# A change to a kernel

A Trainium2 kernel in raw Bass. Each change is traced through the code before it is run; then its result is given, and at the end why.

## The inputs

From the reference program:

~~~python
D_MODEL = 1024
BATCH = 1
SEQ = 512
DEPTH = 2
DEC_BATCH = 8
DEC_SEQ = 1
PAST_LEN = 1024
PAGE_SIZE = 128
HEAD_DIM = 64
A_HEADS = 4
A_KV_HEADS = 2
IDX_HEADS = 4
IDX_DIM = 64
TOPK_MAX = 256
B_HEADS = 4
C_HEADS = 4
D_HEADS = 4
D_GROUPS = 2
D_STATE = 128
D_CONV = 4
D_FF = 2816
FFN_CONV = 3
N_BRANCH = 4
ROPE_THETA = 10000.0
Q_BLOCK = 128
CHUNK = 128
EPS = 1e-6
NEG = -1e30
A_Q = A_HEADS * HEAD_DIM
A_KV = A_KV_HEADS * HEAD_DIM
A_IQ = IDX_HEADS * IDX_DIM
B_W = B_HEADS * HEAD_DIM
C_W = C_HEADS * HEAD_DIM
D_W = D_HEADS * HEAD_DIM
D_BC = D_GROUPS * D_STATE
D_CONV_CH = D_W + 2 * D_BC
IN_SPLITS = (A_Q, A_KV, A_KV, A_IQ, IDX_DIM, IDX_HEADS, B_W, B_W, B_W, C_W, C_W, C_W, C_HEADS, C_HEADS, C_W, D_W, D_CONV_CH, D_HEADS, N_BRANCH * D_MODEL)
IN_W = sum(IN_SPLITS)
kernel_name = 'hybrid_dsa_stickbreak_mlstm_ssd_convffn_step'
f32 = jnp.float32
~~~

The reference program's inputs, by name, type and shape:

~~~text
x_prompt: float32 [1, 512, 1024]
x_sample: float32 [8, 1, 1024]
cache_a_k: float32 [2, 80, 128, 2, 64]
cache_a_v: float32 [2, 80, 128, 2, 64]
cache_a_kidx: float32 [2, 80, 128, 64]
cache_b_k: float32 [2, 80, 128, 4, 64]
cache_b_v: float32 [2, 80, 128, 4, 64]
state_c_C: float32 [2, 8, 4, 64, 64]
state_c_n: float32 [2, 8, 4, 64]
state_c_m: float32 [2, 8, 4]
state_d_conv: float32 [2, 8, 3, 768]
state_d_ssm: float32 [2, 8, 4, 64, 128]
state_ffn_conv: float32 [2, 8, 2, 5632]
page_table: int32 [8, 8]
norm_mix_pre: float32 [2, 1024]
norm_mix_post: float32 [2, 1024]
w_in: float32 [2, 1024, 7760]
c_b_i: float32 [2, 4]
c_b_f: float32 [2, 4]
c_norm: float32 [2, 256]
d_conv_w: float32 [2, 4, 768]
d_conv_b: float32 [2, 768]
d_dt_bias: float32 [2, 4]
d_A_log: float32 [2, 4]
d_D: float32 [2, 4]
d_norm: float32 [2, 256]
w_br_a: float32 [2, 256, 1024]
w_br_b: float32 [2, 256, 1024]
w_br_c: float32 [2, 256, 1024]
w_br_d: float32 [2, 256, 1024]
w_out: float32 [2, 1024, 1024]
norm_ffn_pre: float32 [2, 1024]
norm_ffn_post: float32 [2, 1024]
ffn_up: float32 [2, 1024, 5632]
ffn_conv_w: float32 [2, 3, 5632]
ffn_conv_b: float32 [2, 5632]
ffn_down: float32 [2, 2816, 1024]
~~~

## The kernel

This version passes the check below. Parts that the changes do not touch are left out, as marked.

~~~python
import concourse.bass as bass
from concourse import mybir
from contextlib import ExitStack
L = 2
NPR = 512
NSM = 8
TOK = NPR + NSM
HALF = TOK // 2
DM = 1024
KD = DM // 128
DFF = 2816
JF = DFF // 128
NT = NPR // 128
PAGES = 8
PAST = 1024
POOL = 80
HD = 64
TOPK_P = 128
TOPK_S = 256
RING = 4
SLOT = 8 * 128
NEG = -1e30
TAKEN = -3e38
EPS = 1e-6
AQ, AK, AV, IQ, SM, BQ, BK, BV, CQ, CK, CV, CO, DZ, XX, XB, XC = (
    0, 2, 3, 4, 6, 7, 9, 11, 13, 15, 17, 19, 21, 23, 25, 27)
NPROJ = 29
IKD = 29
NF = 31
MERGED = 23
T_SM, T_AV, T_BV, T_CK, T_CV, T_XX, T_XB = -1, 0, 1, 3, 5, 7, 9
TO_TM = [(SM, T_SM), (AV, T_AV), (BV, T_BV), (BV + 1, T_BV + 1), (CK, T_CK), (CK + 1, T_CK + 1),
         (CV, T_CV), (CV + 1, T_CV + 1), (XX, T_XX), (XX + 1, T_XX + 1), (XB, T_XB), (XB + 1, T_XB + 1)]
V_NPRE, V_NPOST, V_FPRE, V_FPOST, V_CN, V_DN, V_DCW, V_DCB = 0, 8, 16, 24, 32, 34, 36, 60
V_FCW, V_FCB, V_D, V_BI, V_BFD, V_AL, V_SBI, V_SBF, V_SBD, V_SAL = 66, 198, 242, 244, 248, 256, 260, 262, 264, 266
NV = 268
S_N, S_M, S_DC, S_FC = 0, 16, 32, 176
NST = 880
C_ID, C_ONE, C_TRI, C_NTRI, C_NONE, C_PERM, C_DUP1, C_DUP2, C_BLK = (128 * i for i in range(9))
C_SEL = 1152
C_SELP = C_SEL + 512
C_SELS = C_SEL
C_AIW = C_SELP + 256
C_EM = C_AIW + 32
C_EB = C_EM + 8
C_SGN = C_EB + 32
C_EPS = C_SGN + 8
C_COS = C_EPS + 1
C_SIN = C_COS + TOK
NC_ = C_SIN + TOK
OFF = [0, 512, 896, 1152]
TRI_W = 1280
K_REC, V_REC = 512, 384
UPS = PAGES // 2
NU = NSM * UPS
NSPLIT = NPROJ + 32 + 8 + 44 + 22
S_OUT, S_UP, S_DOWN = NPROJ + 32, NPROJ + 40, NPROJ + 84
HI_OF = [15, 16, 17, 18, 19, 20, 9, 10]
K_ORDER = [16, 17, 18, 19, 20] + list(range(16)) + [21]
DOWN_END = [(JF * d + JF - 1) // 8 for d in range(KD)]
CUT = 12
class Signal:
    def __init__(self, sem, per):
        self.sem, self.per, self.n = sem, per, 0
    def nth(self, l, k):
        return self.sem, l * self.per + k + 1
    def all(self, l):
        return self.sem, (l + 1) * self.per
def trunk_kernel(nc, x_in, pages, consts, vecs, states, c_state, d_state, k_c, v_c,
                 w_proj, w_gate, w_br, w_out, w_up, w_down,
                 y_out, ka_o, va_o, ki_o, kb_o, vb_o, pc_o, pn_o, pm_o, dconv_o, dconv_s_o, pssm_o,
# ... lines 72 to 74 left out
    ALU = mybir.AluOpType
    ACT = mybir.ActivationFunctionType
    AX = mybir.AxisListType.X
    ctx = ExitStack()
    with ctx:
        def sb(name, shape, dt=f32):
            return ctx.enter_context(nc.sbuf_tensor(name, shape, dt))
        signals = []
        def sig(name, per):
            s = Signal(ctx.enter_context(nc.semaphore(name)), per)
            signals.append((name, s))
            return s
        X = sb("X", [128, KD, TOK])
        XH = sb("XH", [128, KD, TOK], f32r)
        RB = sb("RB", [128, TOK])
        with nc.sbuf_tensor("FR", [128, NF, TOK], f32r) as FR:
            pass
        F = sb("F", [128, NF, TOK])
        with nc.sbuf_tensor("TM", [128, 11, NT, 128], f32) as TM:
            pass
        WH = sb("WH", [128, 2, SLOT], f32r)
        WL = sb("WL", [128, 2, SLOT], f32r)
        T = sb("T", [128, 11 * NT * 128 - 4 * SLOT])
        R = sb("R", [128, RING, SLOT])
        S = sb("S", [128, 5, TOK])
        with nc.sbuf_tensor("B1", [128, TRI_W], f32) as B1, nc.sbuf_tensor("B2", [128, TRI_W], f32) as B2, \
                nc.sbuf_tensor("B3", [128, TRI_W], f32) as B3:
            pass
        XL = sb("XL", [128, KD, TOK], f32r)
        K = sb("K", [128, NC_])
        V = sb("V", [128, L, NV])
        ST = sb("ST", [128, NST])
        CS = sb("CS", [128, 2, NSM, HD])
        HS = sb("HS", [128, 2, NSM, 128])
        PT = sb("PT", [1, NSM * PAGES], mybir.dt.int32)
        DO = sb("DO", [128, 6, 11])
        FO = sb("FO", [128, 2 * JF, 10])
        RT = sb("RT", [128, NT, 96])
        SMT = sb("SMT", [128, NT, 64])
        NEGA = sb("NEGA", [128, 8])
        SROW = sb("SROW", [128, 512])
        MR = sb("MR", [4, 512])
        ML = sb("ML", [4, 1])
        U4 = sb("U4", [128, 2, NT])
        VU = S[:, 4, 0:512].rearrange("p (v t d) -> p v t d", v=2, t=NT)
        PST = sb("PST", [128, 386])
        M8 = sb("M8", [128, 8])
        MX = sb("MX", [128, 16])
        QI = sb("QI", [64, NSM, 32])
        QA = sb("QA", [128, NSM, 32])
        QB = sb("QB", [128, 2, NSM, 32])
        IWW = sb("IWW", [32, 8])
        DG = sb("DG", [64, 32])
        PA = QB[:, :, :, :].rearrange("p c b h -> p (c b h)")
        SF = S[:, 0:2, :].rearrange("p a t -> p (a t)")
        STM = S[0:8, 2:4, 0:512].rearrange("p a (c d) -> p a c d", d=128)
        SS = sb("SS", [128, 24, 16])
        OS = sb("OS", [128, 32])
        PS = ctx.enter_context(nc.psum_tensor("PS", [128, 8, 512], f32))
        def kc(col, n=128, p0=0, p1=128):
            return K[p0:p1, col:col + n]
        def pair(b):
            return PS[:, b:b + 2, 0:HALF]
        def halves(ap):
            return ap.rearrange("p (a t) -> p a t", a=2)
        def bblock(i, first=0):
            bank, col = ((4, 0), (5, 0), (6, 0), (6, 256))[i]
            return PS[:, bank, col + first:col + NPR - 128 * i]
        PTR = (B3[:, 512:1024], S[:, 4, 0:512])
        ident = kc(C_ID)
# ... lines 145 to 147 left out
        pt_loaded = sig("page_table_loaded", 0)
        st_loaded = sig("states_loaded", 3 * 16)
        slot_full = [sig(f"slot{i}_full", 0) for i in range(RING)]
        tile_used = sig("tile_used", NPROJ + 2 * NU + 40 + 8 + 44 + 22)
        xt_ready = sig("normalised_ready", 16)
        xh_ready = sig("leading_part_ready", 16)
        xl_first = sig("first_chunks_rest_part_ready_again", 4)
        xl_again = sig("rest_part_ready_again", 4)
        w_hi = sig("weight_leading_part_ready", NSPLIT)
        w_lo = sig("weight_rest_part_ready", NSPLIT)
        mg_hi = sig("merged_leading_part_ready", KD)
        mg_lo = sig("merged_rest_part_ready", KD)
        hd_hi = sig("hidden_leading_part_ready", 2 * KD)
        hd_lo = sig("hidden_rest_part_ready", 2 * KD)
        sq_ready = sig("squares_ready", 32)
        sq_added = sig("squares_added", 16)
        sq_summed = sig("squares_summed_by_pe", 16)
        sum_ready = sig("sum_of_squares_ready", 2)
        root_ready = sig("root_ready", 4)
        norm_out = sig("norm_applied", 32)
        proj_out = sig("projection_copied", NPROJ)
        scaled = sig("queries_keys_scaled", 2)
        perm_done = sig("rotated_halves_ready", 7)
# ... lines 171 to 175 left out
        xbc_ready = sig("conv_activated", 6)
        tm_done = sig("transposed", 12)
        tm_ready = sig("token_major_ready", 12)
        sm_v = sig("gate_inputs_ready", 1)
        sm_ln = sig("gate_logs_ready", 2)
# ... lines 181 to 236 left out
        sx_sel = sig("sample_selection_ready", 1)
        sx_bc = sig("sample_selection_broadcast", 1)
# ... lines 239 to 245 left out
        sa_max = sig("sample_a_max", 1)
        sa_exp = sig("sample_a_exp", 1)
# ... lines 248 to 274 left out
        N_STORES = {0: 0}
# ... lines 276 to 279 left out
        FIRST = {"K": CUT, "V": NPROJ + NU, "gate": NPROJ + 2 * NU, "out": NPROJ + 2 * NU + 40,
                 "up": NPROJ + 2 * NU + 48, "down": NPROJ + 2 * NU + 92}
        full_at, at = [], [0] * RING
        for l in range(L):
            for n in range(tiles_per):
                cache = CUT <= n < CUT + NU or FIRST["V"] <= n < FIRST["gate"]
                at[(l * tiles_per + n) % RING] += 32 if cache else 16
                full_at.append(at[(l * tiles_per + n) % RING])
        def slot(l, n):
            return R[:, (l * tiles_per + n) % RING, :]
        def proj(c):
            return c if c < CUT else c + NU
        def tile_done(l, n):
            return tile_used.nth(l, n)
        SPLIT = ([proj(c) for c in range(NPROJ)] + [FIRST["gate"] + 5 * (q // 4) + q % 4 for q in range(32)]
                 + [FIRST["out"] + d for d in range(KD)] + [FIRST["up"] + j for j in range(2 * JF)]
                 + [FIRST["down"] + t for t in range(JF)])
        split_no = {n: m for m, n in enumerate(SPLIT)}
        def half(l, m):
            return (l * NSPLIT + m) % 2
        def full(l, n):
            m = l * tiles_per + n
            return slot_full[m % RING].sem, full_at[m]
        def by_act(u):
            return u >= RING and u % 2 == 1
        def cached(eng, l, n, u, rec, src):
            eng.wait_ge(tile_used.sem, l * tiles_per + n - RING + 1)
            for j in range(2):
                pg = eng.value_load(PT[0:1, 2 * u + j:2 * u + j + 1], min_val=0, max_val=POOL - 1)
                eng.dma_start(slot(l, n)[:, rec * j:rec * (j + 1)],
                              src[l, bass.ds(pg, 1)].rearrange("o p c -> (o p) c")).then_inc(full(l, n)[0], 16)
        block = ctx.enter_context(nc.Block())
        @block.sync
        def _(sp):
            sp.dma_start(PT[:, :], pages).then_inc(pt_loaded.sem, 16)
            for dst, src in ((X[:, :, :], x_in), (K[:, :], consts), (V[:, :, :], vecs)):
                sp.dma_start(dst, src).then_inc(loaded.sem, 16)
            sp.wait_ge(pt_loaded.sem, 16)
            def room(l, n):
                m = l * tiles_per + n
                if m >= RING:
                    sp.wait_ge(tile_used.sem, m - RING + 1)
            def tile(l, n, src, width):
                room(l, n)
                sp.dma_start(slot(l, n)[:, 0:width], src).then_inc(full(l, n)[0], 16)
            for l in range(L):
                if l:
# ... lines 327 to 353 left out
        def _(pe):
            pe.wait_ge(loaded.sem, 48)
            mm = nc.tensor.matmul
            def block_split(w, k, hi, lo, bank, first, last):
                for p, x in ((WH, hi), (WH, lo), (WL, hi)):
                    for a in range(2):
                        i = mm(PS[:, bank + a, 0:HALF], p[:, w, k * 128:(k + 1) * 128],
                               x[:, a * HALF:(a + 1) * HALF], start=first and p is WH and x is hi,
                               stop=last and p is WL)
                return i
            def dense_split(l, n, bank, chunk, before=lambda k: None):
                m = split_no[n]
                pe.wait_ge(*w_hi.nth(l, m))
                pe.wait_ge(*w_lo.nth(l, m))
                for k in range(KD):
                    before(k)
                    hi, lo = chunk(k)
                    i = block_split(half(l, m), k, hi, lo, bank, k == 0, k == KD - 1)
                i.then_inc(tile_used.sem, 1)
            def x_parts(k):
                return XH[:, k, :], XL[:, k, :]
            def normed(l, j):
                return lambda k: pe.wait_ge(*norm_out.nth(l, 8 * j + k))
            def norm_sum(l, j):
                pe.wait_ge(*sq_added.nth(l, 8 * (j // 2) + 7))
                for a in range(2):
                    i = mm(PS[:, 4 + a, 0:HALF], kc(C_ONE), S[:, 2, a * HALF:(a + 1) * HALF], start=True, stop=True)
                i.then_inc(sum_ready.sem, 1)
            def norm_sum_chunks(l, j):
                for k in range(KD):
                    pe.wait_ge(*sq_ready.nth(l, 8 * j + k))
                    for a in range(2):
                        i = mm(PS[:, 4 + a, 0:HALF], kc(C_ONE), S[:, k % 2, a * HALF:(a + 1) * HALF],
                               start=k == 0, stop=k == KD - 1)
                    i.then_inc(sq_summed.sem, 1)
            def finish(i, s):
                i.then_inc(s.sem, 1)
            def values(l, t, h):
                q0 = 64 * (h // 2)
                if t and h == 0:
                    pe.wait_ge(*a_out.nth(l, t - 1))
                pe.wait_ge(*at_trc.nth(l, 4 * t + h))
                for j in range(t + 1):
                    ins = mm(PS[q0:q0 + 64, 2, 128 * (h % 2):128 * (h % 2) + 128], TM[:, T_AV, j, q0:q0 + 64],
                             PTR[h % 2][:, 128 * j:128 * j + 128], start=j == 0, stop=j == t)
                finish(ins, at_pv)
# ... lines 400 to 415 left out
            for l in range(L):
                norm_sum_chunks(l, 0)
                def project(c):
                    if c >= 2:
                        pe.wait_ge(*proj_out.nth(l, c - 2))
                    dense_split(l, proj(c), 2 * (c % 2), x_parts, *[normed(l, 0)] * (c == 0))
# ... lines 422 to 442 left out
                for u in range(NU):
# ... lines 444 to 459 left out
                    for c in range(2):
                        ins = mm(PS[64:96, bank, col:col + 256], QB[:, c, b, :], rec[:, 1 + c],
                                 start=st and c == 0, stop=end and c == 1, skip_group_check=True)
                    ins.then_inc(tile_used.sem, 1)
                finish(mm(PS[0:32, 7, 0:8], K[64:68, C_AIW:C_AIW + 32], F[64:68, SM, NPR:TOK],
                          start=True, stop=True), sx_done)
                for c in range(CUT, NPROJ):
                    project(c)
                    if c == CUT:
                        pe.wait_ge(*sb_zc.nth(l, 0))
                        pe.wait_ge(*sx_iw.nth(l, 0))
                        mm(PS[0:8, 4, :], IWW[:, :], SF[0:32, 0:512], start=True, stop=True)
                        mm(PS[0:8, 5, :], IWW[:, :], SF[0:32, 512:1024], start=True, stop=True)
                        finish(mm(PS[0:8, 7, 0:1], IWW[:, :], SF[0:32, 1024:1025], start=True, stop=True), sx_done)
                    elif c == CUT + 1:
                        for j in range(PAGES):
                            ins = nc.tensor.transpose(PS[:, 6, 32 * j:32 * j + 32], SF[64:96, 128 * j:128 * j + 128],
                                                      K[64:96, C_ID + 64:C_ID + 96])
                        finish(ins, sb_zt)
                    elif c == CUT + 4:
                        pe.wait_ge(*sb_sp.nth(l, 0))
                        mm(PS[:, 7, 0:256], kc(C_NTRI), S[:, 2, 0:256], start=True, stop=False)
                        for k in range(1, PAGES):
                            ins = mm(PS[:, 7, 0:256 - 32 * k], kc(C_NONE), S[:, 2, 32 * k:256], start=False,
                                     stop=k == 7)
                        finish(ins, sb_ac)
                pe.wait_ge(*sx_sel.nth(l, 0))
                for bank, lo, hi in ((4, 0, 512), (5, 512, 1024), (7, 1024, 1025)):
                    ins = mm(PS[32:64, bank, 0:hi - lo], K[0:8, C_EB:C_EB + 32], T[0:8, lo:hi],
                             start=True, stop=True)
                finish(ins, sx_bc)
                pe.wait_ge(*sa_p.nth(l, 0))
                for j in range(PAGES):
                    nc.tensor.transpose(PS[:, 4, 32 * j:32 * j + 32], SF[32:64, 128 * j:128 * j + 128],
                                        K[32:64, C_ID + 32:C_ID + 64])
                finish(mm(PS[:, 7, 0:32], K[32:64, C_ONE:C_ONE + 128], DG[32:64, :], start=True, stop=True), sa_tr)
                pe.wait_ge(*sa_trc.nth(l, 0))
                pe.wait_ge(*sa_own.nth(l, 0))
                pe.wait_ge(*rope_done.nth(l, 5))
                for i, (src, dst) in enumerate(TO_TM):
                    if i >= 4:
                        pe.wait_ge(*tm_ready.nth(l, i - 4))
                    pe.wait_ge(*(xbc_ready.nth(l, src - XX) if src >= XX else proj_out.nth(l, src)))
                    if src == CK:
                        pe.wait_ge(*scaled.nth(l, 1))
                    for t in range(NT):
                        ins = nc.tensor.transpose(PS[:, 4 + i % 4, t * 128:(t + 1) * 128],
                                                  F[:, src, t * 128:(t + 1) * 128], ident)
                    finish(ins, tm_done)
                pe.wait_ge(*sm_cin.nth(l, 0))
                pe.wait_ge(*tm_ready.nth(l, 11))
                CIN = SMT[:, :, 16:24]
                mm(PS[:, 4, 0:32], kc(C_TRI), CIN, start=True, stop=False)
                for k in range(1, NT):
                    ins = mm(PS[:, 4, 8 * k:32], kc(C_ONE), SMT[:, 0:NT - k, 16:24], start=False, stop=k == NT - 1)
                finish(ins, sm_cum)
                pe.wait_ge(*sm_rt.nth(l, 0))
                for t in range(NT):
                    ins = nc.tensor.transpose(PS[0:96, 5, t * 128:(t + 1) * 128], RT[:, t, :], ident)
                finish(ins, sm_tr)
                pe.wait_ge(*xbc_ready.nth(l, 5))
                pe.wait_ge(*q_pad.nth(l, 0))
# ... lines 522 to 551 left out
                def broadcast(v):
                    if v:
                        pe.wait_ge(*ex_arg.nth(l, v - 1))
                    p0 = 0 if v < 4 else 32
                    col = C_SEL + 128 * (v % 4)
                    finish(mm(PS[:, 4, :], K[p0:p0 + 4, col:col + 128], SROW[p0:p0 + 4, :],
                              start=True, stop=True), bc_done)
                broadcast(0)
                for v in range(8):
                    h, c, r0 = v % 4, (v % 4) // 2, 64 * (v % 2)
                    E = (B1, B2)[v % 2]
# ... lines 563 to 639 left out
                    def logits(i, start):
                        return mm(bblock(i), F[r0:r0 + 64, BK + c, 128 * i:128 * i + 128],
                                  F[r0:r0 + 64, BQ + c, 128 * i:NPR], start=start, stop=True)
# ... lines 643 to 645 left out
                    def attend(h):
                        q0 = 64 * (h // 2)
                        finish(mm(PS[:, h % 2, 0:w], F[q0:q0 + 64, AQ + h % 2, 128 * t:128 * t + 128],
                                  F[q0:q0 + 64, AK, 0:w], start=True, stop=True), at_qk)
# ... lines 650 to 690 left out
                def again(k):
                    pe.wait_ge(*(xl_first.nth(l, k) if k < 4 else xl_again.nth(l, k - 4)))
# ... lines 693 to 710 left out
                def merged(k):
                    pe.wait_ge(*mg_hi.nth(l, k))
                    pe.wait_ge(*mg_lo.nth(l, k))
# ... lines 714 to 726 left out
                for d in range(KD):
# ... lines 728 to 730 left out
                        pe.wait_ge(*up_evac.nth(l, 2 * JF - 4 + d))
                    for k in range(JF):
                        t, e = divmod(JF * d + k, 8)
                        n = FIRST["down"] + t
                        m = S_DOWN + t
                        q, bank = K_ORDER[k], 2 * (d % 2)
                        if e == 0 or k == 0:
                            pe.wait_ge(*full(l, n))
                            pe.wait_ge(*w_hi.nth(l, m))
                            pe.wait_ge(*w_lo.nth(l, m))
                        if d == 0:
                            pe.wait_ge(*h_ready.nth(l, q))
                        if q < 2 * KD:
                            if d == 0:
                                pe.wait_ge(*hd_hi.nth(l, q))
                                pe.wait_ge(*hd_lo.nth(l, q))
                            ins = block_split(half(l, m), e, (XH, XL)[q // KD][:, q % KD, :], FR[:, q, :], bank, False,
                                              False)
                        else:
                            for a in range(2):
                                ins = mm(PS[:, bank + a, 0:HALF], slot(l, n)[:, 128 * e:128 * e + 128],
                                         F[:, q, a * HALF:(a + 1) * HALF], start=k == 0, stop=k == JF - 1)
                        if k == JF - 1:
                            ins.then_inc(dn_done.sem, 1)
                            if e == 7:
                                pe.wait_ge(*dn_done.nth(l, d))
                                pe.sem_inc(tile_used.sem, 1)
                        elif e == 7:
                            ins.then_inc(tile_used.sem, 1)
                norm_sum(l, 3)
        @block.scalar
        def _(act):
            A = nc.scalar.activation
            def do(ins, s=act_own):
                ins.then_inc(s.sem, 1)
                s.n += 1
                act.wait_ge(s.sem, s.n)
            stores = [0]
            def store(dst, src):
                act.dma_start(dst, src).then_inc(stored.sem, 16)
            act.wait_ge(loaded.sem, 48)
            act.wait_ge(pt_loaded.sem, 16)
            def squares(l, j, before):
                for k in range(KD):
                    before(k)
                    if k >= 2:
                        act.wait_ge(*sq_summed.nth(l, 8 * (j // 2) + k - 2))
                    do(A(S[:, k % 2, :], X[:, k, :], ACT.Square), sq_ready)
            def split(l, m):
                if m < NSPLIT:
                    act.wait_ge(*full(l, SPLIT[m]))
                    if m >= 2:
                        act.wait_ge(*tile_done(l, SPLIT[m - 2]))
                    elif l:
                        act.wait_ge(*tile_done(l - 1, SPLIT[NSPLIT - 2 + m]))
                    do(A(WH[:, half(l, m), :], slot(l, SPLIT[m]), ACT.Copy), w_hi)
            def leading(l, half):
                for k in range(KD):
                    act.wait_ge(*xt_ready.nth(l, 8 * half + k))
                    do(A(XH[:, k, :], S[:, k % 2, :], ACT.Copy), xh_ready)
            def root(l, j):
                act.wait_ge(*(sum_ready.nth(l, j // 2) if j % 2 else sq_summed.nth(l, 4 * j + 7)))
                do(A(halves(S[:, 3, :]), pair(4), ACT.Sqrt, bias=eps, scale=1.0 / DM), root_ready)
            for l in range(L):
# ... lines 795 to 802 left out
                def wide(ap):
                    return ap.rearrange("p (a c) -> p a c", a=2)
                for c in range(NPROJ):
                    act.wait_ge(*tile_done(l, proj(c)))
                    if c + 2 < NPROJ and c + 2 not in (CUT, CUT + 1):
                        split(l, c + 2)
                    do(A(halves(F[:, c, :]), pair(2 * (c % 2)), ACT.Copy), proj_out)
                    if c == CUT - 1:
                        for u in range(NU):
                            if by_act(u):
                                cached(act, l, FIRST["K"] + u, u, K_REC, k_c)
                        split(l, CUT)
                        split(l, CUT + 1)
                        act.wait_ge(*sx_done.nth(l, 0))
                        do(A(wide(SF[0:32, 0:1024]), PS[0:32, 4:6, :], ACT.Relu))
                        do(A(SF[0:32, 1024:1025], PS[0:32, 6, 0:1], ACT.Relu))
                        do(A(wide(SF[32:64, 0:1024]), PS[32:64, 4:6, :], ACT.Copy))
                        do(A(SF[32:64, 1024:1025], PS[32:64, 6, 0:1], ACT.Copy))
                        do(A(wide(SF[64:96, 0:1024]), PS[64:96, 4:6, :], ACT.Copy), sb_zc)
                    elif c == CUT:
                        act.wait_ge(*sx_done.nth(l, 1))
                        do(A(wide(T[0:8, 0:1024]), PS[0:8, 4:6, :], ACT.Copy))
                        do(A(T[0:8, 1024:1025], PS[0:8, 7, 0:1], ACT.Copy), sx_score)
                    elif c == CUT + 1:
                        act.wait_ge(*sb_zt.nth(l, 0))
                        do(A(S[:, 3, 0:256], PS[:, 6, 0:256], ACT.Copy))
                        do(A(S[:, 4, 0:256], S[:, 3, 0:256], ACT.Abs))
                        do(A(S[:, 4, 0:256], S[:, 4, 0:256], ACT.Exp, scale=-1.0))
                        do(A(S[:, 4, 0:256], S[:, 4, 0:256], ACT.Ln, bias=one), sb_ln)
                    elif c == CUT + 6:
                        act.wait_ge(*sb_arg.nth(l, 0))
                        do(A(PA[:, 256:512], S[:, 3, 0:256], ACT.Exp), sb_a)
                act.wait_ge(*sa_max.nth(l, 0))
                do(A(SF[32:64, 0:1025], SF[32:64, 0:1025], ACT.Exp, bias=MX[32:64, 8:9], scale=0.125,
                     accum_out=MX[32:64, 9:10]), sa_exp)
                act.wait_ge(*sa_tr.nth(l, 0))
                do(A(PA[:, 0:256], PS[:, 4, 0:256], ACT.Copy), sa_trc)
                if l:
                    act.wait_ge(stored.sem, N_STORES_UPTO[l - 1])
                for c in range(7):
                    if c < 6:
                        if c >= 2:
                            pass
                        else:
                            act.wait_ge(*rope_done.nth(l, 5))
                        do(A(S[:, c % 2, :], F[:, XX + c, :], ACT.Identity,
                             bias=V[:, l, V_DCB + c:V_DCB + c + 1],
                             scale=V[:, l, V_DCW + 4 * c + 3:V_DCW + 4 * c + 4]), cv_init)
                    if c >= 1:
                        act.wait_ge(*cv_done.nth(l, c - 1))
                        do(A(DO[:, c - 1, :], F[:, XX + c - 1, NPR - 3:TOK], ACT.Copy), cv_saved)
                        do(A(F[:, XX + c - 1, :], S[:, (c - 1) % 2, :], ACT.Silu), xbc_ready)
                for i, (src, dst) in enumerate(TO_TM):
                    act.wait_ge(*tm_done.nth(l, i))
                    src_t = PS[:, 4 + i % 4, :].rearrange("p (t c) -> p t c", c=128)
                    if dst == T_SM:
                        do(A(SMT[:, :, 48:64], src_t[:, :, 64:80], ACT.Copy), tm_ready)
                    else:
                        do(A(TM[:, dst, :, :], src_t, ACT.Copy), tm_ready)
                act.wait_ge(*sm_v.nth(l, 0))
                do(A(SMT[:, :, 8:16], SMT[:, :, 0:8], ACT.Abs))
                do(A(SMT[:, :, 8:16], SMT[:, :, 8:16], ACT.Exp, scale=-1.0))
                do(A(SMT[:, :, 8:16], SMT[:, :, 8:16], ACT.Ln, bias=one), sm_ln)
                do(A(NEGA[:, 4:8], V[:, l, V_AL:V_AL + 4], ACT.Exp), sm_ln)
                act.wait_ge(*sm_tr.nth(l, 0))
                do(A(SROW[0:96, :], PS[0:96, 5, :], ACT.Copy), sm_row)
                act.wait_ge(*sm_g.nth(l, 0))
                do(A(SROW[0:4, :], SROW[0:4, :], ACT.Copy, scale=-1.0))
                do(A(ML[:, :], MR[:, NPR - 1:NPR], ACT.Copy))
                do(A(MR[:, :], MR[:, :], ACT.Exp, scale=-1.0), sm_em)
                store(pm_o[l], ML[:, :])
                act.wait_ge(*rope_done.nth(l, 5))
# ... lines 875 to 883 left out
                do(A(SS[:, 5:7, :], SS[:, 3:5, :], ACT.Abs))
                do(A(SS[:, 5:7, :], SS[:, 5:7, :], ACT.Exp, scale=-1.0))
                do(A(SS[:, 5:7, :], SS[:, 5:7, :], ACT.Ln, bias=one))
                do(A(SS[:, 17, 0:2], V[:, l, V_SAL:V_SAL + 2], ACT.Exp), r_ln)
                act.wait_ge(*r_arg.nth(l, 0))
                do(A(SS[:, 11:15, :], SS[:, 7:11, :], ACT.Exp), r_exp)
                act.wait_ge(*r_tr.nth(l, 0))
                do(A(S[0:8, 2:4, 0:512], PS[0:8, 0:2, :], ACT.Copy), r_trc)
# ... lines 892 to 895 left out
                def decays(v):
                    h, E = v % 4, (B1, B2)[v % 2]
                    act.wait_ge(*bc_done.nth(l, v))
                    if v >= 2:
                        act.wait_ge(*num_done.nth(l, v - 2))
                    for i in range(NT):
                        col = SMT[:, i, 40 + h:41 + h] if v < 4 else RT[:, i, 32 + h:33 + h]
                        do(A(E[:, OFF[i]:OFF[i] + NPR - 128 * i], PS[:, 4, 128 * i:NPR], ACT.Relu, bias=col,
                             scale=-1.0), ex_arg if i == NT - 1 else act_own)
                    do(A(E[:, :], E[:, :], ACT.Exp, scale=-1.0), ex_done)
# ... lines 906 to 970 left out
                def merged_leading(k):
                    act.wait_ge(*br_used.nth(l, 4 * k + 3))
                    do(A(FR[:, HI_OF[k], :], F[:, MERGED + k, :], ACT.Copy), mg_hi)
# ... lines 974 to 985 left out
                def evac(l, j, d, out):
                    do(A(halves(F[:, out + d, :]), pair(2 * (d % 2)), ACT.Copy))
                    if d >= 2:
                        act.wait_ge(*sq_added.nth(l, 8 * (j // 2) + d - 2))
                    else:
                        act.wait_ge(*(br_used.nth(l, 31) if j == 1 else h_ready.nth(l, JF - 1)))
                    do(A(halves(S[:, d % 2, :]), pair(2 * (d % 2)), ACT.Square), sq_ready)
# ... lines 993 to 1024 left out
                for t in range(JF):
# ... lines 1026 to 1029 left out
                    if t + 2 < JF:
                        split(l, S_DOWN + t + 2)
                    elif l + 1 < L:
                        split(l + 1, t + 2 - JF)
                root(l, 3)
        @block.vector
        def _(dve):
            v_ = nc.vector
            def do(ins, s=dve_own):
                ins.then_inc(s.sem, 1)
                s.n += 1
                dve.wait_ge(s.sem, s.n)
            def tt(out, a, b, op, s=dve_own):
                do(v_.tensor_tensor(out, a, b, op), s)
            def stt(out, a, sc, b, o0, o1, s=dve_own):
                do(v_.scalar_tensor_tensor(out, a, sc, b, o0, o1), s)
            def ts(out, a, s1, s2, o0, o1, s=dve_own):
                do(v_.tensor_scalar(out, a, s1, s2, o0, o1), s)
# ... lines 1048 to 1050 left out
            def add_squares(l, j, k):
                    dve.wait_ge(*sq_ready.nth(l, 8 * j + k))
                    if k == 0:
                        do(v_.tensor_copy(S[:, 2, :], S[:, 0, :]), sq_added)
                    else:
                        tt(S[:, 2, :], S[:, 2, :], S[:, k % 2, :], ALU.add, sq_added)
            def split(l, m):
                if m < NSPLIT:
                    dve.wait_ge(*w_hi.nth(l, m))
                    tt(WL[:, half(l, m), :], slot(l, SPLIT[m]), WH[:, half(l, m), :].bitcast(f32), ALU.subtract, w_lo)
            def pre_norm(l, j, col):
                dve.wait_ge(*root_ready.nth(l, j))
                do(v_.reciprocal(RB[:, :], S[:, 3, :]))
                def rest(k):
                    dve.wait_ge(*xh_ready.nth(l, 4 * j + k))
                    tt(XL[:, k, :], S[:, k % 2, :], XH[:, k, :].bitcast(f32), ALU.subtract, norm_out)
                for k in range(KD):
                    if k >= 2:
                        rest(k - 2)
                    stt(S[:, k % 2, :], X[:, k, :], V[:, l, col + k:col + k + 1], RB[:, :], ALU.mult, ALU.mult,
                        xt_ready)
                rest(6)
                rest(7)
            def post_norm(l, j, col, out):
                if j == 1:
                    for k in range(KD):
                        split(l, S_OUT + k + 2)
                        add_squares(l, j, k)
                else:
                    for t in range(JF):
# ... lines 1081 to 1083 left out
                        if t + 2 < JF:
                            split(l, S_DOWN + t + 2)
                        elif l + 1 < L:
                            split(l + 1, t + 2 - JF)
                dve.wait_ge(*root_ready.nth(l, j))
                do(v_.reciprocal(S[:, 3, :], S[:, 3, :]))
# ... lines 1090 to 1092 left out
            for l in range(L):
                def vc(col, n=1, p0=0, p1=128):
                    return V[p0:p1, l, col:col + n]
# ... lines 1096 to 1099 left out
                def rotate(i):
                    dve.wait_ge(*perm_done.nth(l, i))
                    if i < 5:
                        c = [AQ, AQ + 1, AK, IQ, IQ + 1][i]
                        tt(S[:, 0, :], F[:, c, :], kc(C_COS, TOK), ALU.mult)
                        tt(halves(S[:, 1, :]), pair(4 + 2 * (i % 2)), halves(kc(C_SIN, TOK)), ALU.mult, perm_used)
                        tt(F[:, c, :], S[:, 0, :], S[:, 1, :], ALU.add, rope_done)
                    elif i == 5:
                        tt(halves(S[:, 0, :]), pair(6), halves(kc(C_COS, TOK)), ALU.mult, perm_used)
                    else:
                        tt(halves(S[:, 1, :]), pair(4), halves(kc(C_SIN, TOK)), ALU.mult, perm_used)
                        tt(F[:, IKD, :], S[:, 0, :], S[:, 1, :], ALU.add, rope_done)
                for m in range(CUT):
                    if m >= 2:
                        split(l, m)
                    if m >= CUT - 2:
                        for i in range(2 * (m - CUT + 2), 2 * (m - CUT + 2) + 2):
                            rotate(i)
                for i in range(4, 7):
# ... lines 1119 to 1121 left out
                def place(t, h):
                    return t.rearrange("p b c -> p (b c)")[:, h:h + 36 * 7 + 1:36]
                for h in range(4):
                    r0 = 64 * (h % 2)
                    do(v_.tensor_copy(place(QI[:, :, :], h), F[r0:r0 + 64, IQ + h // 2, NPR:TOK]))
                    do(v_.tensor_copy(place(QB[r0:r0 + 64, h // 2, :, :], h), F[r0:r0 + 64, BQ + h // 2, NPR:TOK]))
                    r0 = 64 * (h // 2)
                    do(v_.tensor_copy(place(QA[r0:r0 + 64, :, :], h), F[r0:r0 + 64, AQ + h % 2, NPR:TOK]),
                       q_pad if h == 3 else dve_own)
                split(l, CUT)
                split(l, CUT + 1)
                dve.wait_ge(*sx_done.nth(l, 0))
                stt(IWW[:, :], PS[0:32, 7, 0:8], 1.0 / 16, K[0:32, C_EM:C_EM + 8], ALU.mult, ALU.mult, sx_iw)
                dve.wait_ge(*sx_score.nth(l, 0))
                m = CUT + 2
                for k in range(TOPK_S // 8):
                    if k % 2 == 0 and m < NPROJ:
                        split(l, m)
                        m += 1
                    if k == 4:
                        dve.wait_ge(*sb_ln.nth(l, 0))
                        stt(S[:, 2, 0:256], S[:, 3, 0:256], 0.0, S[:, 4, 0:256], ALU.max, ALU.add, sb_sp)
                    if k == 8:
                        dve.wait_ge(*sb_ac.nth(l, 0))
                        tt(S[:, 3, 0:256], S[:, 3, 0:256], PS[:, 7, 0:256], ALU.add, sb_arg)
                    do(v_.max(M8[0:8, :], T[0:8, 0:PAST + 1]))
                    do(v_.match_replace(T[0:8, 0:PAST + 1], M8[0:8, :], T[0:8, 0:PAST + 1], TAKEN))
                while m < NPROJ:
                    split(l, m)
                    m += 1
                ts(T[0:8, 0:PAST + 1], T[0:8, 0:PAST + 1], TAKEN / 2, None, ALU.is_le, ALU.bypass, sx_sel)
                def wide(ap):
                    return ap.rearrange("p (a c) -> p a c", a=2)
                dve.wait_ge(*sx_bc.nth(l, 0))
                ts(wide(T[32:64, 0:1024]), PS[32:64, 4:6, :], -NEG, NEG, ALU.mult, ALU.add)
                ts(T[32:64, 1024:1025], PS[32:64, 7, 0:1], -NEG, NEG, ALU.mult, ALU.add)
                tt(SF[32:64, 0:1025], SF[32:64, 0:1025], T[32:64, 0:1025], ALU.add)
                do(v_.reduce_max(MX[32:64, 8:9], SF[32:64, 0:1025], AX))
                ts(MX[32:64, 8:9], MX[32:64, 8:9], -0.125, None, ALU.mult, ALU.bypass, sa_max)
                dve.wait_ge(*sa_exp.nth(l, 0))
                do(v_.reciprocal(MX[32:64, 9:10], MX[32:64, 9:10]))
                ts(SF[32:64, 0:1025], SF[32:64, 0:1025], MX[32:64, 9:10], None, ALU.mult, ALU.bypass)
                ts(DG[32:64, :], K[32:64, C_ID + 32:C_ID + 64], SF[32:64, 1024:1025], None, ALU.mult, ALU.bypass,
                   sa_p)
                dve.wait_ge(*sa_tr.nth(l, 0))
# ... lines 1167 to 1179 left out
                dve.wait_ge(*scaled.nth(l, 1))
                dve.wait_ge(*tm_ready.nth(l, 0))
                t0 = SMT[:, :, 48:64]
                def bc3(ap, n, axis_len):
                    return ap.unsqueeze(1).to_broadcast([128, n, axis_len])
# ... lines 1185 to 1201 left out
                tt(MR[:, :], SROW[0:4, :], PS[64:68, 5, :], ALU.add, sm_g)
                dve.wait_ge(*tm_ready.nth(l, 9))
                for c in range(2):
                    x4 = TM[:, T_XX + c, :, :].rearrange("p t (h d) -> p t h d", h=2)
                    tt(x4, x4, SMT[:, :, 28 + 2 * c:30 + 2 * c].unsqueeze(3).to_broadcast([128, NT, 2, HD]), ALU.mult)
                def fs(c0):
                    return F[:, c0:c0 + 2, NPR:TOK]
                def ss(i):
                    return SS[:, i, :].rearrange("p (c b) -> p c b", c=2)
                def bb(col):
                    return vc(col, 2).unsqueeze(2).to_broadcast([128, 2, NSM])
# ... lines 1213 to 1254 left out
                    def over(i):
                        return SS[:, i, 8 * c:8 * c + 8].unsqueeze(2).to_broadcast([128, NSM, wide])
# ... lines 1257 to 1273 left out
                for v in range(8):
                    h, c, r0 = v % 4, (v % 4) // 2, 64 * (v % 2)
                    E = (B1, B2)[v % 2]
# ... lines 1277 to 1354 left out
                def merged_rest(k):
                    dve.wait_ge(*mg_hi.nth(l, k))
                    tt(FR[:, MERGED + k, :], F[:, MERGED + k, :], FR[:, HI_OF[k], :].bitcast(f32), ALU.subtract, mg_lo)
# ... lines 1358 to 1391 left out
                for k in range(2 * KD):
                    dve.wait_ge(*hd_hi.nth(l, k))
                    tt(FR[:, k, :], F[:, k, :], (XH, XL)[k // KD][:, k % KD, :].bitcast(f32), ALU.subtract, hd_lo)
                post_norm(l, 3, V_FPOST, JF)
        @block.gpsimd
        def _(pool):
            g_ = nc.gpsimd
            def do(ins, s=pool_own):
                ins.then_inc(s.sem, 1)
                s.n += 1
                pool.wait_ge(s.sem, s.n)
            def diagonal(buf, i, base):
                return g_.affine_select(out=buf[:, OFF[i]:OFF[i] + 128], in_=buf[:, OFF[i]:OFF[i] + 128],
                                        pattern=[[1, 128]], compare_op=ALU.is_ge, fill=0.0, base=base,
                                        channel_multiplier=-1)
            pool.wait_ge(loaded.sem, 48)
            for l in range(L):
                pool.wait_ge(*proj_out.nth(l, BQ + 1))
                do(g_.tensor_scalar(F[:, BQ:BQ + 2, :], F[:, BQ:BQ + 2, :], 0.125, None, ALU.mult), scaled)
                pool.wait_ge(*proj_out.nth(l, CK + 1))
                do(g_.tensor_scalar(F[:, CK:CK + 2, :], F[:, CK:CK + 2, :], 0.125, None, ALU.mult), scaled)
                pool.wait_ge(*r_trc.nth(l, 0))
                for s in range(8):
                    if s >= 2:
                        pool.wait_ge(*r_bc.nth(l, s - 2))
                    md = (B1, B2)[s % 2]
                    id8 = K[0:8, C_ID:C_ID + 8]
                    if s < 4:
                        out = md[0:8, 0:1024].rearrange("p (h b d) -> p h b d", h=2, b=NSM)
                        for hh in range(2):
                            do(g_.tensor_tensor(out[:, hh], STM[:, s // 4, s % 4, 64 * hh:64 * hh + 64].unsqueeze(1)
                                                .to_broadcast([8, NSM, HD]),
                                                id8.unsqueeze(2).to_broadcast([8, NSM, HD]), ALU.mult),
                               r_md if hh else pool_own)
                    else:
                        out = md[0:8, 0:1024].rearrange("p (b d) -> p b d", b=NSM)
                        do(g_.tensor_tensor(out, STM[:, s // 4, s % 4, :].unsqueeze(1).to_broadcast([8, NSM, 128]),
                                            id8.unsqueeze(2).to_broadcast([8, NSM, 128]), ALU.mult), r_md)
                for v in range(8):
                    h, c, r0, E = v % 4, (v % 4) // 2, 64 * (v % 2), (B1, B2)[v % 2]
                    pool.wait_ge(*ex_done.nth(l, v))
                    for i in range(NT):
                        do(diagonal(E, i, 0))
                    if v >= 2:
                        pool.wait_ge(*num_done.nth(l, v - 2))
                    src = TM[:, T_CV + c, :, r0:r0 + 64] if v < 4 else TM[:, T_XX + c, :, r0:r0 + 64]
                    for i in range(NT):
                        last = OFF[i] + NPR - 128 * i - 1
# ... lines 1440 to 1443 left out
                for t in range(NT):
                    pool.wait_ge(*ix_sum.nth(l, t))
                    blk = B3[:, 128 * t:128 * t + 128]
                    do(g_.affine_select(out=blk, in_=blk, pattern=[[-1, 128]], compare_op=ALU.is_ge, fill=NEG,
                                        base=0, channel_multiplier=1), ix_mask)
                    pool.wait_ge(*sp_done.nth(l, t))
                    for i in range(NT):
                        do(diagonal(B1, i, -1), sp_mask if i == NT - 1 else pool_own)
                    pool.wait_ge(*a_exp.nth(l, t))
                    for i in range(NT):
                        do(diagonal(B2, i, -1), a_mask if i == NT - 1 else pool_own)
                pool.wait_ge(*pv_done.nth(l, 3))
                for k in range(4):
                    rest = T[:, 0:TOK]
# ... lines 1458 to 1460 left out
N_MID, N_END, N_ALL = 15, 17, 17
N_STORES_MID = [16 * (N_ALL * l + N_MID) for l in range(L)]
N_STORES_UPTO = [16 * N_ALL * (l + 1) for l in range(L)] + [16 * (N_ALL * L + 1)]
def _f(a, *order):
    return a
def kernel(**inputs):
# ... lines 1467 to 1487 left out
    def tiles(m, kk, nn):
        return m.reshape(L, kk, 128, nn, 128).transpose(0, 3, 2, 1, 4).reshape(L, nn, 128, kk * 128)
# ... lines 1490 to 1500 left out
    def fm(v, n):
        return v.reshape(L, n, 128).transpose(0, 2, 1)
    def bcast(v):
        return np.broadcast_to(v[:, None, :], (L, 128, v.shape[1]))
    def heads(v):
        return np.repeat(v.reshape(L, 2, 2), 64, 2).transpose(0, 2, 1)
# ... lines 1507 to 1562 left out
    def dram(name):
        arr[name] = np.ascontiguousarray(arr[name])
        return nc.dram_tensor(name, arr[name].shape, dt_of(arr[name].dtype), kind="ExternalInput").ap()
# ... lines 1566 to 1570 left out
    outs = {n: nc.dram_tensor(n, s, mybir.dt.float32, kind="ExternalOutput").ap() for n, s in shapes.items()}
# ... lines 1572 to 1577 left out
    def rows(t, c):
        return t.reshape(L, -1, c, TOK).transpose(0, 3, 2, 1).reshape(L, TOK, -1)
# ... lines 1580 to 1607 left out
~~~

## The check

Each version is built for the chip and then run in the instruction-level simulator with its race detector on. The run must end, and the outputs must be finite and agree with the reference within bounds. A version can fail by a data race, a semaphore race, a deadlock, NaN or inf, wrong values, a read of memory that it has not written, or a refusal by the build. The simulator fills memory that was never written with NaN and refuses most reads of bytes that still belong to an earlier tile.

## Change 1, to the kernel above

~~~diff
--- before.py
+++ after.py
@@ -483,11 +483,12 @@
                             ins = mm(PS[:, 7, 0:256 - 32 * k], kc(C_NONE), S[:, 2, 32 * k:256], start=False,
                                      stop=k == 7)
                         finish(ins, sb_ac)
-                pe.wait_ge(*sx_sel.nth(l, 0))
-                for bank, lo, hi in ((4, 0, 512), (5, 512, 1024), (7, 1024, 1025)):
-                    ins = mm(PS[32:64, bank, 0:hi - lo], K[0:8, C_EB:C_EB + 32], T[0:8, lo:hi],
-                             start=True, stop=True)
-                finish(ins, sx_bc)
+                    elif c == NPROJ - 3:
+                        pe.wait_ge(*sx_sel.nth(l, 0))
+                        for bank, lo, hi in ((4, 0, 512), (5, 512, 1024), (7, 1024, 1025)):
+                            ins = mm(PS[32:64, bank, 0:hi - lo], K[0:8, C_EB:C_EB + 32], T[0:8, lo:hi],
+                                     start=True, stop=True)
+                        finish(ins, sx_bc)
                 pe.wait_ge(*sa_p.nth(l, 0))
                 for j in range(PAGES):
                     nc.tensor.transpose(PS[:, 4, 32 * j:32 * j + 32], SF[32:64, 128 * j:128 * j + 128],
@@ -832,13 +833,21 @@
                     elif c == CUT + 6:
                         act.wait_ge(*sb_arg.nth(l, 0))
                         do(A(PA[:, 256:512], S[:, 3, 0:256], ACT.Exp), sb_a)
-                act.wait_ge(*sa_max.nth(l, 0))
-                do(A(SF[32:64, 0:1025], SF[32:64, 0:1025], ACT.Exp, bias=MX[32:64, 8:9], scale=0.125,
-                     accum_out=MX[32:64, 9:10]), sa_exp)
+                    elif c == NPROJ - 2:
+                        act.wait_ge(*sa_max.nth(l, 0))
+                        do(A(SF[32:64, 0:1025], SF[32:64, 0:1025], ACT.Exp, bias=MX[32:64, 8:9], scale=0.125,
+                             accum_out=MX[32:64, 9:10]), sa_exp)
                 act.wait_ge(*sa_tr.nth(l, 0))
                 do(A(PA[:, 0:256], PS[:, 4, 0:256], ACT.Copy), sa_trc)
                 if l:
                     act.wait_ge(stored.sem, N_STORES_UPTO[l - 1])
+                def token_major(i):
+                    act.wait_ge(*tm_done.nth(l, i))
+                    src_t = PS[:, 4 + i % 4, :].rearrange("p (t c) -> p t c", c=128)
+                    if TO_TM[i][1] == T_SM:
+                        do(A(SMT[:, :, 48:64], src_t[:, :, 64:80], ACT.Copy), tm_ready)
+                    else:
+                        do(A(TM[:, TO_TM[i][1], :, :], src_t, ACT.Copy), tm_ready)
                 for c in range(7):
                     if c < 6:
                         if c >= 2:
@@ -852,13 +861,9 @@
                         act.wait_ge(*cv_done.nth(l, c - 1))
                         do(A(DO[:, c - 1, :], F[:, XX + c - 1, NPR - 3:TOK], ACT.Copy), cv_saved)
                         do(A(F[:, XX + c - 1, :], S[:, (c - 1) % 2, :], ACT.Silu), xbc_ready)
-                for i, (src, dst) in enumerate(TO_TM):
-                    act.wait_ge(*tm_done.nth(l, i))
-                    src_t = PS[:, 4 + i % 4, :].rearrange("p (t c) -> p t c", c=128)
-                    if dst == T_SM:
-                        do(A(SMT[:, :, 48:64], src_t[:, :, 64:80], ACT.Copy), tm_ready)
-                    else:
-                        do(A(TM[:, dst, :, :], src_t, ACT.Copy), tm_ready)
+                    token_major(c)
+                for i in range(7, len(TO_TM)):
+                    token_major(i)
                 act.wait_ge(*sm_v.nth(l, 0))
                 do(A(SMT[:, :, 8:16], SMT[:, :, 0:8], ACT.Abs))
                 do(A(SMT[:, :, 8:16], SMT[:, :, 8:16], ACT.Exp, scale=-1.0))
@@ -1057,7 +1062,9 @@
             def split(l, m):
                 if m < NSPLIT:
                     dve.wait_ge(*w_hi.nth(l, m))
-                    tt(WL[:, half(l, m), :], slot(l, SPLIT[m]), WH[:, half(l, m), :].bitcast(f32), ALU.subtract, w_lo)
+                    v_.tensor_tensor(WL[:, half(l, m), :], slot(l, SPLIT[m]), WH[:, half(l, m), :].bitcast(f32),
+                                     ALU.subtract).then_inc(w_lo.sem, 1)
+                    dve.wait_ge(*w_lo.nth(l, m))
             def pre_norm(l, j, col):
                 dve.wait_ge(*root_ready.nth(l, j))
                 do(v_.reciprocal(RB[:, :], S[:, 3, :]))
@@ -1133,11 +1140,7 @@
                 dve.wait_ge(*sx_done.nth(l, 0))
                 stt(IWW[:, :], PS[0:32, 7, 0:8], 1.0 / 16, K[0:32, C_EM:C_EM + 8], ALU.mult, ALU.mult, sx_iw)
                 dve.wait_ge(*sx_score.nth(l, 0))
-                m = CUT + 2
                 for k in range(TOPK_S // 8):
-                    if k % 2 == 0 and m < NPROJ:
-                        split(l, m)
-                        m += 1
                     if k == 4:
                         dve.wait_ge(*sb_ln.nth(l, 0))
                         stt(S[:, 2, 0:256], S[:, 3, 0:256], 0.0, S[:, 4, 0:256], ALU.max, ALU.add, sb_sp)
@@ -1146,9 +1149,6 @@
                         tt(S[:, 3, 0:256], S[:, 3, 0:256], PS[:, 7, 0:256], ALU.add, sb_arg)
                     do(v_.max(M8[0:8, :], T[0:8, 0:PAST + 1]))
                     do(v_.match_replace(T[0:8, 0:PAST + 1], M8[0:8, :], T[0:8, 0:PAST + 1], TAKEN))
-                while m < NPROJ:
-                    split(l, m)
-                    m += 1
                 ts(T[0:8, 0:PAST + 1], T[0:8, 0:PAST + 1], TAKEN / 2, None, ALU.is_le, ALU.bypass, sx_sel)
                 def wide(ap):
                     return ap.rearrange("p (a c) -> p a c", a=2)
@@ -1408,6 +1408,11 @@
             for l in range(L):
                 pool.wait_ge(*proj_out.nth(l, BQ + 1))
                 do(g_.tensor_scalar(F[:, BQ:BQ + 2, :], F[:, BQ:BQ + 2, :], 0.125, None, ALU.mult), scaled)
+                for m in range(CUT + 2, NPROJ):
+                    pool.wait_ge(*w_hi.nth(l, m))
+                    g_.tensor_tensor(WL[:, half(l, m), :], slot(l, SPLIT[m]), WH[:, half(l, m), :].bitcast(f32),
+                                     ALU.subtract).then_inc(w_lo.sem, 1)
+                    pool.wait_ge(*w_lo.nth(l, m))
                 pool.wait_ge(*proj_out.nth(l, CK + 1))
                 do(g_.tensor_scalar(F[:, CK:CK + 2, :], F[:, CK:CK + 2, :], 0.125, None, ALU.mult), scaled)
                 pool.wait_ge(*r_trc.nth(l, 0))
~~~

### Trace

1. Hunks in order.
   - PE: the selection broadcast (`sx_sel` wait, three matmuls into banks 4, 5, 7 at partitions 32:64, `sx_bc`) moves into the projection loop at `c == NPROJ - 3` = 26.
   - ACT: the sample softmax exponential (`sa_max`, `sa_exp`, `SF`, `MX`) moves into the loop at `c == NPROJ - 2` = 27.
   - ACT: `token_major(i)` replaces the later loop. Trips 0..6 are interleaved with the convolution and 7..11 follow it (`tm_done`, `tm_ready`, `TM`, `SMT`).
   - DVE: `split` no longer goes through `do`. It increments `w_lo` directly and waits for `w_lo.nth(l, m)`.
   - DVE: splits 14..28 leave the top-k loop and its tail.
   - Pool: splits 14..28 are added between the two `scaled` operations, writing `WL` and incrementing `w_lo`.

2. Broadcast at c = 26. Could PE block there for ever? `sx_sel` comes after 32 top-k rounds on DVE. Those need `sx_score` (ACT at c = 12), `sb_ln` (ACT at c = 13, from PE `sb_zt` at 13) and `sb_ac` (PE at c = 16). All are issued before PE's c = 26, and the rounds no longer wait for `w_hi`. Projection 26 needs `w_lo` 26, now from Pool, which does not wait for the top-k. The branches 12, 13, 16 and 26 of the `elif` chain are distinct. No cycle here.

3. Banks for that broadcast. Projections use `2 * (c % 2)` and the next bank, so banks 0..3. In banks 4 and 5 the earlier reader is ACT's copy of `PS[0:8, 4:6, :]`, which precedes `sx_score` and therefore `sx_sel`. In bank 7 DVE read `PS[:, 7, 0:256]` in round 8, before `sx_sel`. ACT's `PS[0:8, 7, 0:1]` is also before `sx_score`. The writes are ordered after the old readers, and DVE reads after `sx_bc`.

4. ACT at c = 27. It first waits for tile 27 and copies the projection, then waits for `sa_max`. DVE gets there from `sx_bc`, which PE signalled after c = 26. Can PE still do c = 28? `project(28)` needs `proj_out` 26 and `w_hi` 28, and ACT made `split(l, 28)` at c = 26. Then `sa_exp` lets DVE reach `sa_p`, which PE awaits after the loop. The chain closes. `SF[32:64]` passes from DVE to ACT by `sa_max` and back by `sa_exp`.

5. `token_major` interleaved. Entries 0..6 of `TO_TM` are SM, AV, BV, BV+1, CK, CK+1, CV. None satisfies `src >= XX`, so none needs a convolution result. On trip 0, PE needs `sa_trc` (ACT, earlier), `sa_own`, `rope_done` and `proj_out`. On trip 4 it needs `tm_ready` 0 and `scaled` 1. On trip 6 it needs `tm_ready` 2, already given. The later entries 8..11 need `xbc_ready` 0..3, issued before the second loop. The DVE lines holding the convolution and `sa_own` are left out; the printed ones show no cycle.

6. Do the earlier `TM` writes strike live weights? `TM` shares its bytes with `WH` (words 0..2047), `WL` (2048..4095) and `T` (4096..5631). Trips 1..6 write `TM` slabs 0..5, that is words 0..3071, in `WH` and `WL` only. Each follows `tm_done`, which PE gives after projection 28, and projection 28 waited for both parts. `SMT[:, :, 48:64]` is a separate buffer.

7. Pool's progress. It starts the splits after `proj_out` 8. Split 14 needs `w_hi` 14, from ACT at c = 12; split 28 needs ACT at c = 26. Then `CK` scaling follows, and its printed waiters come after the projections. All operands are in SBUF, with both inputs on all 128 partitions; the Trainium skill's GPSIMD page bars PSUM only. Pool's `WL` half 0 for m = 14 was last read by PE at m = 12, and ACT's `w_hi` 14 follows `tile_done(l, SPLIT[12])`. In layer 1, `NSPLIT` = 135 flips the parity for writer and reader alike.

8. `w_lo` now has two incrementing engines. For l = 0, DVE gives m = 0..13, values 1..14, and Pool gives m = 14..28, values 15..29 if the order holds. Is Pool's increment for 14 ordered after DVE's for 13?
   - DVE runs `split(l, CUT)` then `split(l, CUT+1)`; the second waits only for `w_hi` 13 after its own m = 12.
   - ACT gives `w_hi` 12 and 13, does its copies after `sx_done` 0, then at c = 12 waits for `tile_done(l, proj(12))` and calls `split(l, 14)`.
   - That `split` waits for `full` and `tile_done(l, SPLIT[12])` again.
   - PE's projection 12 waits for `w_hi.nth(l, 12)` and `w_lo.nth(l, 12)`, value 13. It does not wait for value 14.
   - PE's `sx_iw` wait, which would imply DVE had finished split 13, comes after projection 12 has incremented `tile_used`.

9. Could the tile loads close the gap? Tile `proj(14)` = 46 needs `tile_used` ≥ 43, meaning tile 42, a cache tile. `full` therefore adds nothing about split 13. The two `sx_done` waits do not help either: the first is signalled by PE before projection 12, and ACT waits for the second only after `split(l, 14)`. So no path runs from DVE's increment 13 to Pool's increment 14.

10. Consequence by numbers. With `w_lo` at 13, DVE's subtraction for m = 13 may be unfinished while PE completes projection 12, ACT raises `w_hi` to 15 and Pool completes m = 14. `w_lo` becomes 14 from Pool's increment. DVE's `dve.wait_ge(*w_lo.nth(l, 13))` and PE's `pe.wait_ge(*w_lo.nth(l, 13))` both ask for 14, and DVE's can pass on the wrong increment. PE could then read `WL` half 1 before it is written. The Trainium skill's architecture page treats each engine as its own instruction stream tied to others only by semaphores, so timing is no ordering. The usual schedule has projection 12 lasting longer than one subtraction, so values would likely stay right.

11. The other handovers of `w_lo`. From Pool 28 to DVE 29: DVE must first pass `sa_tr`, which PE gives after projection 28 waited for value 29. Ordered. From DVE 134 to the next layer is DVE alone. Layer 1 repeats the fault at 13/14. Dropping the `s.n` count is harmless, since `nth` gives absolute values.

12. Weighing. The moved broadcast, exponential and transposed copies close on their waits. The remaining fault is one semaphore fed by two engines with no order at 13/14, where a wait can be met by either engine's increment. It first arises in layer 0, and a detector that judges by ordering rather than by timing should report it even though the numbers would probably come out right. The forecast is a semaphore race; the main doubt is whether the detector looks past the order actually run.

Verdict before the run: it fails with a semaphore race (chance of passing: 24 in 100).

### Result

The version failed with a semaphore race.

~~~text
SemaphoreRace: Pool (I-29931) increments semaphore 113:weight_rest_part_ready from 14 to 15 and is not ordered after DVE (I-25231)'s wait for it >= 14, which can be met by DVE (I-25229) (incremented it to 14) and also by this update: on hardware the wait may pass after either.
~~~

## Trying a fix

Steps 8 to 10 found this. Pool's `w_lo` update for m = 14 (I-29931, 14 to 15) is unordered with DVE's wait for 14 (I-25231), meant for DVE's increment I-25229. Pool must first wait for `w_lo.nth(l, CUT + 1)`, once per layer.

~~~diff
--- before.py
+++ after.py
@@ -1409,4 +1409,5 @@
                 pool.wait_ge(*proj_out.nth(l, BQ + 1))
                 do(g_.tensor_scalar(F[:, BQ:BQ + 2, :], F[:, BQ:BQ + 2, :], 0.125, None, ALU.mult), scaled)
+                pool.wait_ge(*w_lo.nth(l, CUT + 1))
                 for m in range(CUT + 2, NPROJ):
                     pool.wait_ge(*w_hi.nth(l, m))
~~~

Only DVE supplies the counts up to 14, or up to 149 in layer 1, so Pool's update then follows every increment that the DVE and PE waits counted. Pool's first `scaled` update precedes the new wait, and splits 12 and 13 need nothing printed from its later work, so no new cycle shows. No count or buffer changes. The left-out convolution and `sa_own` lines are the main doubt, since a second fault may have been hidden. Chance of passing: 83 in 100.

The patched version passed the check.

The pass confirms that the added wait closes the reported race; the patched version was not run on a chip. The patch cures the fault and gives up only the overlap of Pool's split 14 with DVE's split 13. "Only DVE supplies the counts up to 14, or up to 149 in layer 1" is false for layer 1: Pool gave 15 to 29. "Pool must first wait" is too strong: waiting for `sx_iw.nth(l, 0)` would also give an order.

## Why change 1 failed

The message reports the missing order. The rule is that an increment that a wait did not count is safe when it is ordered after the wait, or after the increments that the wait counted. Here it was ordered after neither. Before the change, DVE alone incremented `w_lo`, so its own program order protected these lines.

Harm on a chip is unclear: PE uses split 13 only in `project(13)`, after `pe.wait_ge(*sx_iw.nth(l, 0))`. DVE issues that `stt` behind the subtraction, and the Trainium skill calls VectorE's queue strict FIFO but its DRAIN no visibility fence.

The trace in hindsight. The forecast was right. Steps 8 and 9 decided it.

Step 10 overreaches with "PE could then read `WL` half 1 before it is written". It leaves out that `project(13)` comes after the `sx_iw` wait that step 8 itself names, and DVE's `stt` for `sx_iw` is queued behind that subtraction; early reading is not established.

The closing doubt, "whether the detector looks past the order actually run", is settled: in the run DVE made 14 first, and the check still objected.

Step 10's timing remark is a guess. Step 5 rested on left-out convolution lines; the pass of the patched version supports it in the simulator only.

To carry over. When part of a semaphore's increments moves to another engine, check at each handover that the new engine's first increment is ordered after every wait for the old engine's last value, or after the increments which that wait counts. A wait by the new engine for that last value supplies the order; a semaphore for each engine, with the waits renumbered, removes the need for it.
